# A change to a kernel

A Trainium2 kernel in Tile. Each change is traced through the code before it is run; then its result is given, and at the end why.

## The inputs

From the reference program:

~~~python
D_MODEL = 1024
BATCH = 1
SEQ = 1024
DEPTH = 2
HEAD_DIM = 64
N_HEADS = D_MODEL // HEAD_DIM
HEADS_A = 3 * N_HEADS // 8
HEADS_B = N_HEADS // 4
KV_HEADS_B = HEADS_B // 2
HEADS_C = N_HEADS - HEADS_A - HEADS_B
DILATED_PAIRS = ((128, 1), (512, 4), (2048, 16))
WINDOW_B = 128
MLSTM_CHUNK = 64
CONV_WIDTH = 5
FORGET_BIAS_LO = 3.0
FORGET_BIAS_HI = 6.0
N_BUCKETS = 32
REL_MAX_DIST = 1024
D_FF = -(-8 * D_MODEL // (3 * 256)) * 256
PLE_DIM = 256
EPS = 1e-6
NEG = -1e30
COL_SIZES = (HEADS_A * HEAD_DIM,) * 3 + (HEADS_B * HEAD_DIM, KV_HEADS_B * HEAD_DIM, KV_HEADS_B * HEAD_DIM) + (HEADS_C * HEAD_DIM,) * 4 + (4 * HEADS_C,)
D_IN = sum(COL_SIZES)
kernel_name = "hybrid_dilated_swa_mlstm_encoder"
_drawn_inputs = setup_inputs
def setup_inputs(seed: int = 0) -> dict:
    key = jax.random.key(seed)
    ks = jax.random.split(key, 16)
    f32 = jnp.float32
    def nrm(k, shape, s):
        return jax.random.normal(k, shape, f32) * s
    fb = jnp.linspace(FORGET_BIAS_LO, FORGET_BIAS_HI, HEADS_C, dtype=f32)
    zb = jnp.zeros((HEADS_C,), f32)
    return {
        'x': nrm(ks[0], (BATCH, SEQ, D_MODEL), 1.0),
        'p': nrm(ks[1], (DEPTH, BATCH, SEQ, PLE_DIM), 1.0),
        'rel_bias': nrm(ks[2], (N_BUCKETS, HEADS_A + HEADS_B), 0.2),
        'attn_norm': 1.0 + nrm(ks[3], (DEPTH, D_MODEL), 0.05),
        'w_in': nrm(ks[4], (DEPTH, D_MODEL, D_IN), D_MODEL ** -0.5),
        'qk_conv': nrm(ks[5], (DEPTH, CONV_WIDTH, 2 * HEADS_C * HEAD_DIM), CONV_WIDTH ** -0.5),
        'gate_bias': jnp.concatenate([zb, fb, zb, fb])[None] + nrm(ks[6], (DEPTH, 4 * HEADS_C), 0.1),
        'sink_logits': nrm(ks[7], (DEPTH, HEADS_B), 0.5),
        'mlstm_norm': 1.0 + nrm(ks[8], (DEPTH, HEADS_C * HEAD_DIM), 0.05),
        'w_out': nrm(ks[9], (DEPTH, D_MODEL, D_MODEL), D_MODEL ** -0.5),
        'ffn_norm': 1.0 + nrm(ks[10], (DEPTH, D_MODEL), 0.05),
        'w_up': nrm(ks[11], (DEPTH, D_MODEL, 2 * D_FF), D_MODEL ** -0.5),
        'w_down': nrm(ks[12], (DEPTH, D_FF, D_MODEL), D_FF ** -0.5),
        'ple_proj': nrm(ks[13], (DEPTH, PLE_DIM, D_MODEL), PLE_DIM ** -0.5),
        'ple_gate': nrm(ks[14], (DEPTH, D_MODEL, D_MODEL), D_MODEL ** -0.5),
        'final_norm': 1.0 + nrm(ks[15], (D_MODEL,), 0.05),
    }
def setup_inputs(seed=0):
    import zlib
    import numpy as np
    out = dict(_drawn_inputs(seed))
    spreads = {}
    factors = {'sink_logits': 64.0, 'rel_bias': 2.682}
    for name, (base, spread) in spreads.items():
        noise = np.random.default_rng([zlib.crc32(name.encode()), seed]).standard_normal(out[name].shape)
        drawn = base * np.exp(spread * noise) if base else spread * noise
        out[name] = __import__('jax').numpy.asarray(drawn.astype(out[name].dtype))
    for name, factor in factors.items():
        out[name] = (out[name] * factor).astype(out[name].dtype)
    return out
~~~

## The kernel

This version passes the check below. Parts that the changes do not touch are left out, as marked.

~~~python
import math
from contextlib import ExitStack
import numpy as np
import concourse.bass as bass
import concourse.tile as tile
from concourse import bacc as _bacc
from concourse import mybir
from concourse._compat import with_exitstack
from concourse.bass_utils import run_bass_kernel_spmd
from concourse.masks import make_identity
F32 = mybir.dt.float32
F32R = mybir.dt.float32r
AF = mybir.ActivationFunctionType
OP = mybir.AluOpType
AX = mybir.AxisListType
PSUM = bass.MemoryType.PSUM
DRAM = bass.MemoryType.DRAM
P = 128
S = 1024
D = 1024
DEPTH = 2
HD = 64
HA, HB, HC = 6, 4, 6
DFF = 2816
NFF = DFF // P
PLE = 256
NB = 32
EPS = 1e-6
NEG = -1e30
KT = D // P
NCH = S // P
GROUPS = ((64, 1, 1), (64, 4, 1), (128, 8, 2), (128, 1, 1))
FFN_CHUNKS = (8, 6, 6, 2)
NHEAD = 2
TAGS = {'pd': 'a', 'pn': 'a', 'psc': 'a', 'ppt': 'a', 'po': 'a', 'pk': 'a', 'pl': 'a', 'pss': 'a', 'psi': 'a', 'pso': 'a', 'pgc': 'a', 'a': 5, 's': 1}
NLATE = 2
NIN = 26
def ap_of(base, dims, offset):
    return bass.AP(base.tensor, base.offset + offset, dims)
def mix(*streams):
    live = [[0.0, i, g, rate] for i, (g, rate) in enumerate(streams)]
    now = 0.0
    while live:
        for s in sorted(live, key=lambda e: e[:2]):
            try:
                cost = next(s[2])
            except StopIteration:
                live.remove(s)
                break
            if cost is not None:
                now = max(now, s[0])
                s[0] += cost * s[3]
                break
            s[0] = max(s[0], now)
        else:
            raise RuntimeError("every stream waits for another")
def drain(g):
    for _ in g:
        pass
class Trunk:
    def __init__(self, ctx, tc, t):
        self.tc, self.nc, self.t = tc, tc.nc, t
        self.pinned = False
        self.tags = None
        ent = ctx.enter_context
        self.const = ent(tc.tile_pool(name="const", bufs=1))
        self.big = ent(tc.tile_pool(name="big", bufs=16))
        self.rhs = ent(tc.tile_pool(name="rhs", bufs=32))
        self.sm = ent(tc.tile_pool(name="sm", bufs=2))
        self.dram = ent(tc.tile_pool(name="dram", bufs=1, space=DRAM))
        self.att = None
        self.n = 0
        self.jobs = []
        self.njob = 0
        self.idma = 0
        self.isplit = 0
        self.wslot = self.slot
        self.beside = False
        self.weng = None
        self.spare = []
        self.ahead = 1
        self.raw = {}
        self.hl = {}
    def nm(self, s):
        self.n += 1
        return f"{s}{self.n}"
    def slot(self, s, dt=F32):
        return self.big.tile([P, S], dt, tag="s4", name=self.nm(s))
    def aslot(self, s, dt=F32):
        return self.att.tile([P, S], dt, tag="a4", name=self.nm(s), bufs=7)
    def half(self, s, dt=F32):
        return self.sm.tile([P, 512], dt, tag="s2", name=self.nm(s), bufs=10)
    def bank(self, s, tag="a"):
        if tag == "a" and self.tags:
            tag = self.tags.get(s, "s")
        return self.ps.tile([P, 512], F32, tag=tag, name=self.nm(s), bufs=(self.tags or {}).get(tag, 6 if tag == "a" else 2))
    def pairs(self, n, s, pool=None):
        pool = pool or self.rhs
        return [[tuple(pool.tile([P, 512], F32R, tag="hl", name=self.nm(s)) for _ in range(2)) for _ in range(2)]
                for _ in range(n)]
    def split(self, pair, src, cs=slice(0, 512), eng=None):
        nc = self.nc
        hi, lo = pair
        self.pin(nc.scalar.copy(hi[:, cs], src))
        self.pin((eng or nc.vector).tensor_tensor(lo[:, cs], src, hi.bitcast(F32)[:, cs], OP.subtract))
    def pin(self, ins):
        if self.pinned:
            self.tc.keep_in_program_order(ins)
    def plan(self, shape, *srcs):
        self.jobs.append((shape, srcs))
    def load(self, j):
        nc = self.nc
        while self.idma < len(self.jobs):
            shape, srcs = self.jobs[self.idma]
            if self.idma > j + (self.ahead if len(srcs) == 1 else 1):
                break
            n = math.prod(shape)
            ws = []
            for src in srcs:
                w = self.slot("wr")
                dst = w[:, :n]
                if len(shape) == 2:
                    dst = dst.rearrange("p (f c) -> p f c", f=shape[0])
                nc.sync.dma_start(dst, src)
                ws.append(w)
            self.raw[self.idma] = ws, n
            self.idma += 1
    def fetch(self, j, further=1):
        self.load(j)
        while self.isplit < len(self.jobs) and self.isplit <= j + further:
            if len(self.jobs[self.isplit][1]) > 1:
                break
            (w,), n = self.raw.pop(self.isplit)
            hl = self.wslot("wh", F32R), self.wslot("wl", F32R)
            self.split(hl, w[:, :n], slice(0, n), self.weng)
            self.hl[self.isplit] = hl
            self.isplit += 1
    def factors(self, j, skip=0):
        nc = self.nc
        self.load(j)
        (a, b), _ = self.raw.pop(j)
        self.isplit = j + 1
        ops = self.hl[j] = []
        lo, hi = slice(0, 512), slice(512, 1024)
        def put(src):
            w = self.slot("wf", F32R)
            ops.append((w[:, lo], w[:, hi]))
            self.split(ops[-1], src)
        for cs in (lo, hi)[skip:]:
            put(a[:, cs])
            yield
        s1, s2 = (self.fs.tile([P, 512], F32, tag="s", name=self.nm("s")) for _ in range(2))
        nc.gpsimd.tensor_tensor(s1, b[:, lo], b[:, hi], OP.add)
        nc.gpsimd.tensor_tensor(s2, s1, a[:, lo], OP.subtract)
        put(s2)
        yield
        put(s1)
        yield
        nc.gpsimd.tensor_tensor(s2, a[:, hi], s2, OP.subtract)
        put(s2)
        yield
        nc.gpsimd.tensor_tensor(s1, a[:, lo], b[:, lo], OP.subtract)
        put(s1)
        yield
        put(b[:, hi])
    def take(self, further=1):
        j = self.njob
        self.njob += 1
        self.fetch(j, further)
        return self.hl.pop(j)
    def product(self, hl, rhs, hf, ps, c0=0):
        nc = self.nc
        hi, lo = hl
        n = len(rhs)
        for k, r in enumerate(rhs):
            rh, rl = r[hf]
            ks = slice(c0 + k * P, c0 + k * P + P)
            nc.tensor.matmul(ps, hi[:, ks], rh, start=k == 0, stop=False)
            nc.tensor.matmul(ps, hi[:, ks], rl, start=False, stop=False)
            nc.tensor.matmul(ps, lo[:, ks], rh, start=False, stop=k == n - 1)
            if k < n - 1:
                yield 650.0
    def dense(self, rhs, halves, *evacs, after=(), tag="d"):
        hls = [self.take(int(e is evacs[-1] and len(evacs) == 1)) for e in evacs]
        steps, late = iter(after), []
        for hf in halves:
            for i, evac in enumerate(evacs):
                ps = self.bank("pd", "a" if self.r and after and (hf or i > 1) else tag)
                yield from self.product(hls[i], rhs, hf, ps)
                late.append((evac, hf, slice(hf * 512, hf * 512 + 512), ps))
                for step in next(steps, ()):
                    step()
                if not self.r or self.r[hf]:
                    for e, *args in late:
                        e(*args)
                    late.clear()
                yield 650.0
    def setup(self):
        nc, t, c = self.nc, self.t, self.const
        self.ident = c.tile([P, P], F32, name="ident")
        make_identity(nc, self.ident)
        one = self.half("one")[:, 0:P]
        nc.vector.memset(one, 1.0)
        self.ones = c.tile([P, P], F32R, name="ones")
        nc.vector.tensor_copy(self.ones, one)
        self.eps = c.tile([P, 1], F32, name="eps")
        nc.vector.memset(self.eps, EPS)
    def settings(self):
        nc, t, c = self.nc, self.t, self.const
        self.convw = c.tile([P, DEPTH, 6, 5], F32, name="convw")
        nc.sync.dma_start(self.convw, t["convw"])
        self.mnorm = c.tile([P, DEPTH, 3], F32, name="mnorm")
        nc.sync.dma_start(self.mnorm, t["mnorm"])
        nc.vector.tensor_scalar(self.mnorm, self.mnorm, 0.5, None, OP.mult)
        self.gbias = c.tile([64, DEPTH, 2], F32, name="gbias")
        nc.sync.dma_start(self.gbias, t["gbias"])
        self.sink = c.tile([P, DEPTH * HB], F32, name="sink")
        nc.sync.dma_start(self.sink, ap_of(t["sink"], [[0, P], [1, DEPTH * HB]], 0))
        self.nsink = c.tile([P, DEPTH * HB], F32, name="nsink")
        nc.vector.tensor_scalar(self.nsink, self.sink, -1.0, None, OP.mult)
    def tables(self):
        nc, t = self.nc, self.t
        n = 4 * (HA + HB)
        self.vecd = self.dram.tile([4, HA + HB, 512], F32, name="vecd")
        self.vrep = self.dram.tile([4, HA + HB, P, 512], F32, name="vrep")
        tb = self.att.tile([P, 3, 512], F32, tag="va", name=self.nm("tb"), bufs=2)
        rb, oh, mk = (tb[:, i] for i in range(3))
        tr = self.aslot("tr", F32R)
        ohr, rbr = tr[:, 0:512], tr[:, 512:]
        nc.sync.dma_start(oh, t["onehot"])
        nc.gpsimd.memset(rb[:, :n], 0.0)
        for g in range(4):
            nc.sync.dma_start(rb[g * NB : g * NB + NB, g * (HA + HB) : (g + 1) * (HA + HB)], t["rel_bias"])
        nc.sync.dma_start(mk[:n], t["bandmask"])
        nc.gpsimd.tensor_copy(ohr, oh)
        nc.vector.tensor_copy(rbr[:, :n], rb[:, :n])
        nc.vector.tensor_tensor(rbr[:, n : 2 * n], rb[:, :n], rbr[:, :n].bitcast(F32), OP.subtract)
        ps = self.bank("pv")
        for i in range(2):
            nc.tensor.matmul(ps[:n], rbr[:, i * n : i * n + n], ohr, start=i == 0, stop=i == 1)
        nc.vector.tensor_tensor(mk[:n], ps[:n], mk[:n], OP.add)
        nc.sync.dma_start(self.vecd.rearrange("g h c -> (g h) c"), mk[:n])
    def copies(self):
        nc = self.nc
        for g in range(4):
            h0, nh = (HA, HB) if g == 3 else (0, HA)
            nc.sync.dma_start(self.vrep[g, h0 : h0 + nh], ap_of(self.vecd, [[512, nh], [0, P], [1, 512]], (g * (HA + HB) + h0) * 512))
    def scratch(self):
        self.xd = self.dram.tile([KT, P, S], F32, name="xd")
        self.ud = self.dram.tile([3, S, HA * 66], F32, name="ud")
        self.yd = self.dram.tile([S, (HA + HC) * HD], F32, name="yd")
        self.sgd = self.dram.tile([3, P, S], F32, name="sgd")
        self.gd = self.dram.tile([NFF, P, S], F32, name="gd")
        self.md = self.dram.tile([64, S], F32, name="md")
        self.ad = self.dram.tile([64, NCH], F32, name="ad")
    def toeplitz(self, dst, g, h0, nh, width, shift, rows):
        src = ap_of(self.vrep, [[511, rows], [P * 512, nh], [1, width]], (g * (HA + HB) + h0) * P * 512 + shift)
        self.nc.sync.dma_start(dst, src)
    def squares(self, acc, xs, k):
        nc = self.nc
        a = acc[k % 2]
        if k < 2:
            nc.scalar.activation(a, xs, AF.Square)
        else:
            sq = self.half("sq")
            nc.scalar.activation(sq, xs, AF.Square)
            (nc.gpsimd if k in (2, 4) else nc.vector).tensor_tensor(a, a, sq, OP.add)
    def rsqrt(self, r, v, t, scale):
        nc = self.nc
        nc.scalar.activation(r, v, AF.Ln, scale=scale, bias=self.eps)
        nc.vector.tensor_scalar(t, v, -0.5 * scale, -0.5 * EPS, OP.mult, OP.add)
        nc.scalar.activation(r, r, AF.Exp, scale=-0.5)
        nc.vector.tensor_tensor(t, t, r, OP.mult)
        nc.vector.tensor_tensor(t, t, r, OP.mult)
        nc.vector.scalar_tensor_tensor(r, t, 1.5, r, OP.add, OP.mult)
    def logs(self):
        self.tc.keep_in_program_order(self.nc.scalar.preload_act_table_set("natural_log_exp_and_others"))
    def rstd(self, acc):
        nc = self.nc
        ps = self.bank("pn")
        for i, a in enumerate(acc):
            hl = self.half("ah", F32R), self.half("al", F32R)
            self.split(hl, a)
            nc.tensor.matmul(ps, self.ones, hl[0], start=i == 0, stop=False)
            nc.tensor.matmul(ps, self.ones, hl[1], start=False, stop=i == 1)
        r, t = self.half("rs"), self.half("rt")
        self.rsqrt(r, ps, t, 1.0 / D)
        return r
    def normalise(self, x, gi, acc, h, hf):
        return lambda: self.normed(x, gi, self.rstd(acc), h, hf)
    def normed(self, x, gi, r, h, hf):
        nc = self.nc
        cs = slice(hf * 512, hf * 512 + 512)
        for k in range(KT):
            y = self.half("ny")
            h[k][hf] = tuple(self.rhs.tile([P, 512], F32R, tag="hl", name=self.nm("h")) for _ in range(2))
            hi, lo = h[k][hf]
            nc.vector.scalar_tensor_tensor(y, x[k][:, cs], self.g[:, gi, k : k + 1], r, OP.mult, OP.mult)
            nc.scalar.copy(hi, y)
            if k % 2:
                nc.gpsimd.tensor_tensor(lo, y, hi.bitcast(F32), OP.subtract)
            else:
                nc.vector.tensor_tensor(lo, y, hi.bitcast(F32), OP.subtract)
    def ev_copy(self, dst, scale=None):
        nc = self.nc
        def f(hf, cs, ps):
            if self.r and self.beside:
                nc.scalar.copy(dst[:, cs], ps)
                nc.gpsimd.tensor_tensor(dst[:, cs], dst[:, cs], self.r[hf], OP.mult)
            elif self.r:
                nc.vector.scalar_tensor_tensor(dst[:, cs], ps, scale or 1.0, self.r[hf], OP.mult, OP.mult)
            elif scale is None:
                nc.scalar.copy(dst[:, cs], ps)
            else:
                nc.scalar.activation(dst[:, cs], ps, AF.Copy, scale=scale)
        return f
    def ev_parts(self, n, tls):
        def f(hf, cs, ps):
            s = 0.125 if n == "q" else 1.0
            if self.r:
                y = self.spare.pop() if self.spare else self.half("qk")
                self.nc.vector.scalar_tensor_tensor(y, ps, s, self.r[hf], OP.mult, OP.mult)
                ps, s = y, 1.0
            self.parts(n, tls, cs, ps, s)
        return f
    def parts(self, n, tls, cs, src, s=1.0):
        nc = self.nc
        heads = (slice(0, 64), slice(64, 128))
        for e, own in enumerate(heads):
            other = heads[1 - e]
            nc.scalar.activation(tls[e][own, cs], src[own], AF.Copy, scale=s)
            hi = tls[e][own, cs].bitcast(F32)
            lo = tls[2][own, cs] if n == "q" else tls[e][other, cs]
            if s == 1.0:
                nc.vector.tensor_tensor(lo, src[own], hi, OP.subtract)
            else:
                nc.vector.scalar_tensor_tensor(lo, src[own], s, hi, OP.mult, OP.subtract)
            if n == "q":
                nc.scalar.activation(tls[e][other, cs], src[own], AF.Copy, scale=s)
    def tokens(self, tl, g, T):
        if g == 0:
            return tl[:, T * P : T * P + P]
        if g == 1:
            return tl.rearrange("p (n r) -> p r n", r=4)[:, T // 2, (T % 2) * P : (T % 2) * P + P]
        return tl.rearrange("p (n r) -> p r n", r=8)[:, T, :]
    def values(self, vt, g, dst):
        nc = self.nc
        for i in range(2):
            ps = self.bank("pvt")
            for j in range(4):
                nc.tensor.transpose(ps[:, j * P : j * P + P], self.tokens(vt, g, 4 * i + j), self.ident)
            src = ps.rearrange("p (t h d) -> p t h d", t=4, h=2)
            if i:
                nc.scalar.copy(dst[:, 4:8, :, 0:64], src)
            else:
                nc.vector.tensor_copy(dst[:, 0:4, :, 0:64], src)
    def pipe(self, units, stages, lag):
        n = len(units)
        for i in range(n + lag[-1]):
            for s in range(len(stages) - 1, -1, -1):
                u = i - lag[s]
                if 0 <= u < n:
                    r = stages[s](units[u])
                    while r is None:
                        yield None
                        r = stages[s](units[u])
                    yield r
    def group_a(self, z):
        nc = self.nc
        units = [(p, g, T) for p in range(3) for g in range(3) for T in range(NCH)]
        st = {}
        def begin(p):
            va = self.att.tile([P, 3, NCH, 2, 65], F32, tag="va", name=self.nm("va"), bufs=2)
            nc.gpsimd.memset(va[:, :, :, :, 64:65], 1.0)
            vt = z.pop(("v", p))
            for g in range(3):
                self.values(vt, g, va[:, g])
            del vt
            b0, b1 = self.aslot("b"), self.aslot("b")
            self.toeplitz(b0[:, 0:512].rearrange("p (h w) -> p h w", h=2), 0, 2 * p, 2, 256, 191, P)
            bw = b0[:, 512:768].rearrange("p (h w) -> p h w", h=2)
            self.toeplitz(bw[0:64], 0, 2 * p, 2, P, 191, 64)
            self.toeplitz(bw[64:128], 0, 2 * p, 2, P, 255, 64)
            self.toeplitz(b0[:, 768:1024].rearrange("p (h w) -> p h w", h=2), 2, 2 * p, 2, P, 255, P)
            self.toeplitz(b1[:, :768].rearrange("p (h w) -> p h w", h=2), 1, 2 * p, 2, 384, 127, P)
            st["b", p], st["v", p] = (b0, b1), va
        def bias(p, g, T, e):
            b0, b1 = st["b", p]
            if g == 0:
                return b0[:, 512 + e * P : 640 + e * P] if T == 7 else b0[:, e * 256 : e * 256 + 256]
            if g == 1:
                o = e * 384 + (0 if T % 2 else P)
                return b1[:, o : o + 256]
            return b0[:, 768 + e * P : 896 + e * P]
        def score(u):
            p, g, T = u
            cost = 0.0
            if g == 0 and T == 0:
                if ("k", p) not in z:
                    return None
# ... lines 401 to 403 left out
            us = self.sm.tile([P, 2, 66], F32, tag="us", name=self.nm("us"), bufs=6)
            wide = P if g == 2 or (g == 0 and T == 7) else 256
            pss = [self.bank("psc") for _ in range(2)]
            for i in range(2):
                for e in range(2):
                    hp = slice(e * 64, e * 64 + 64) if i else slice(0, P)
                    qt, kt = q[2 if i else e][hp], k[e][hp]
                    o = pss[e][:, :wide]
                    fl = dict(start=i == 0, stop=i == 1)
                    if g == 0 and T == 7:
                        nc.tensor.matmul(o[0:64], qt[:, 960:1024], kt[:, 896:1024], **fl)
                        nc.tensor.matmul(o[64:128], qt[:, 0:64].bitcast(F32), kt[:, 0:128].bitcast(F32), **fl)
# ... lines 416 to 423 left out
            for e in range(2):
                w = slice(e * wide, e * wide + wide)
                nm = us[:, e, 65:66]
                nc.vector.tensor_tensor_reduce(pr[:, w], pss[e][:, :wide], bias(p, g, T, e), -1.0, 3e38, OP.add, OP.min, nm)
                nc.scalar.activation(pr[:, w], pr[:, w], AF.Exp, bias=nm, scale=-1.0)
            st[u] = (pr, wide, us)
            if g == 2 and T == NCH - 1:
                z.pop(("q", p)), z.pop(("k", p)), st.pop(("b", p))
            return cost + 3.4 * wide
        def flip(u):
            pr, wide, us = st[u]
            pt = self.bank("ppt")
            n = 2 * wide
            for b in range(n // P):
                nc.tensor.transpose(pt[:, b * P : b * P + P], pr[:, b * P : b * P + P], self.ident)
            pT = self.half("pT")
            nc.scalar.copy(pT[:, :wide], pt[:, :wide])
            nc.vector.tensor_copy(pT[:, wide:n], pt[:, wide:n])
            st[u] = (pT, wide, us)
            return 109.0 * (n // P)
        def weigh(u):
            p, g, T = u
            pT, wide, us = st.pop(u)
            va = st["v", p][:, g]
            po = self.bank("po")
            for e in range(2):
                o = po[:, e * 65 : e * 65 + 65]
                w0 = e * wide
                if g == 0 and T == 7:
                    nc.tensor.matmul(o[0:64], pT[:, w0 : w0 + 64], va[:, 7, e, :], start=True, stop=True)
                    nc.tensor.matmul(o[64:128], pT[:, w0 + 64 : w0 + 128], va[:, 0, e, :], start=True, stop=True)
                elif g == 2:
                    nc.tensor.matmul(o, pT[:, w0 : w0 + P], va[:, T, e, :], start=True, stop=True)
                else:
                    t0 = T if g == 0 else (T // 2) * 2
                    nc.tensor.matmul(o, pT[:, w0 : w0 + P], va[:, t0, e, :], start=True, stop=False)
                    nc.tensor.matmul(o, pT[:, w0 + P : w0 + 256], va[:, t0 + 1, e, :], start=False, stop=True)
            nc.vector.tensor_copy(us[:, :, 0:65], po[:, :130].rearrange("p (e d) -> p e d", e=2))
            flat = us.rearrange("p e d -> p (e d)")
            ud = self.ud[g][:, p * 132 : p * 132 + 132]
            if g == 0 and T < 7:
                nc.sync.dma_start(ud[64 + T * P : 192 + T * P], flat)
            elif g == 0:
# ... lines 467 to 470 left out
            else:
                nc.sync.dma_start(ud.rearrange("(n r) c -> r n c", r=8)[T], flat)
            if g == 2 and T == NCH - 1:
                st.pop(("v", p))
            return 213.0 * 2 * (wide // P)
        yield from self.pipe(units, (score, flip, weigh), (0, 2, 4))
    def combine_a(self):
        nc = self.nc
        def join(T, w, u):
            nc.vector.reciprocal(w[:, 3], u[:, :, 64])
            y = self.half("ya")
            nc.vector.tensor_tensor(y[:, :384].rearrange("p (h d) -> p h d", d=HD), u[:, :, 0:64],
                                    w[:, 3].unsqueeze(2).broadcast_to([P, HA, HD]), OP.mult)
            nc.sync.dma_start(self.yd[T * P : T * P + P, 0:384], y[:, :384])
        last = None
        for T in range(NCH):
# ... lines 487 to 492 left out
            w = self.sm.tile([P, 4, HA], F32, tag="w3", name=self.nm("w3"))
# ... lines 494 to 508 left out
    def group_b(self, li, z, yT):
# ... lines 510 to 512 left out
        def begin():
            n = NCH * 2 * 65
            tile = self.att.tile([P, 3 * n], F32, tag="va", name=self.nm("va"), bufs=2)
# ... lines 516 to 520 left out
            more = self.att.tile([P, 3, S], F32R, tag="va", name=self.nm("qk"), bufs=2)
# ... lines 522 to 532 left out
        def span(T):
            t0 = max(T - 1, 0)
            return t0, min(T + 2, NCH) - t0
        def score(u):
# ... lines 537 to 541 left out
            if h == 0:
                st["m", T] = self.sm.tile([P, HB], F32, tag="mb", name=self.nm("mb"), bufs=4)
# ... lines 544 to 546 left out
            n = nt * P
            ps = self.bank("psc")
            q, k = st["q"][h % 2], st["k"][h // 2]
            ts, ks = slice(T * P, T * P + P), slice(t0 * P, t0 * P + n)
# ... lines 551 to 559 left out
        def flip(u):
# ... lines 561 to 563 left out
            pr = st[u]
            pt = self.bank("ppt")
            for b in range(nt):
                nc.tensor.transpose(pt[:, b * P : b * P + P], pr[:, b * P : b * P + P], self.ident)
# ... lines 568 to 574 left out
        def weigh(u):
# ... lines 576 to 578 left out
            if h == 0:
                st["o", T] = self.bank("po")
            po = st["o", T]
            o = po[:, h * 65 : h * 65 + 65]
            for b in range(nt):
                nc.tensor.matmul(o, pT[:, b * P : b * P + P], st["v"][:, t0 + b, h // 2, :], start=b == 0, stop=b == nt - 1)
            if h == HB - 1:
                mb = st.pop(("m", T))
                nc.vector.tensor_tensor(mb, mb, self.sink[:, li * HB : li * HB + HB], OP.add)
                nc.scalar.activation(mb, mb, AF.Exp)
                pv = po[:, : HB * 65].rearrange("p (h d) -> p h d", d=65)
                nc.vector.tensor_tensor(mb, mb, pv[:, :, 64], OP.add)
                nc.vector.reciprocal(mb, mb)
                y = self.half("yb")
                nc.vector.tensor_tensor(y[:, :256].rearrange("p (h d) -> p h d", d=HD), pv[:, :, 0:64],
                                        mb.unsqueeze(2).broadcast_to([P, HB, HD]), OP.mult)
                st["y", T] = y
            return 213.0 * nt
        def turn(u):
# ... lines 598 to 600 left out
            y = st.pop(("y", T))
            pt = self.bank("pyt")
            for f in range(2):
                nc.tensor.transpose(pt[:, f * P : f * P + P], y[:, f * P : f * P + P], self.ident)
# ... lines 605 to 611 left out
    def turn(self, li, yT):
        nc = self.nc
        for i in range(2):
# ... lines 615 to 621 left out
            for f in range(6):
                if f >= 3:
                    sg = self.half("sg")
                    nc.sync.dma_start(sg, self.sgd[f - 3][:, i * 512 : i * 512 + 512])
                pt = self.bank("pyt")
                for j in range(4):
                    nc.tensor.transpose(pt[:, j * P : j * P + P], ys[j][:, f * P : f * P + P], self.ident)
# ... lines 629 to 648 left out
    def gates(self, li, ig, fg):
        nc = self.nc
        R = 64
# ... lines 652 to 669 left out
            def v(x):
                return x[rr] if st == 1 else x[rr, ::-1]
# ... lines 672 to 674 left out
        ex = self.sm.tile([64, 3, NCH], F32, tag="gex", name=self.nm("gex"), bufs=1)
# ... lines 676 to 697 left out
        self.cols = self.sm.tile([P, NCH, 4, 2, HC], F32, tag="cols", name=self.nm("cols"), bufs=1)
        for i, q in enumerate((q1, q2)):
            for n in range(2):
                ps = self.bank("pgc")
                for c in range(4):
                    nc.tensor.transpose(ps[:, c * P : c * P + P], q[:, (4 * n + c) * P : (4 * n + c) * P + P], self.ident)
# ... lines 704 to 707 left out
        self.alt = self.sm.tile([P, 2, 3, NCH], F32, tag="alt", name=self.nm("alt"), bufs=1)
# ... lines 709 to 711 left out
    def group_c(self, li, va, q, k):
        nc = self.nc
        cols = self.cols
        self.rc = self.sm.tile([P, NCH, HC], F32, tag="rc", name=self.nm("rc"), bufs=1)
        st = self.att.tile([P, NCH, 3, 2, 65], F32, tag="va", name=self.nm("cst"), bufs=2)
        nc.gpsimd.memset(st[:, 0, :, 0], 0.0)
        nc.gpsimd.memset(st[:, NCH - 1, :, 1], 0.0)
        def local(c, d):
            pk = self.bank("pk")
            for f in range(3):
                nc.tensor.transpose(pk[:, f * P : f * P + P], k[f][:, c * P : c * P + P], self.ident)
            ke = self.half("ke")
            nc.vector.tensor_tensor(ke[:, :384].rearrange("p (h d) -> p h d", d=HD), pk[:, :384].rearrange("p (h d) -> p h d", d=HD),
                                    cols[:, c, 1, d].unsqueeze(2).broadcast_to([P, HC, HD]), OP.mult)
            return ke
        def advance(c, d, ke):
            pl = self.bank("pl")
            for p in range(3):
                nc.tensor.matmul(pl[:, p * 130 : p * 130 + 130], ke[:, p * P : p * P + P],
                                 va[:, p, c].rearrange("p h d -> p (h d)"), start=True, stop=True)
            n = c + 1 - 2 * d
            new, old = st[:, n, :, d], st[:, c, :, d]
            nc.vector.tensor_tensor(new, old, self.alt[:, d, :, c : c + 1].broadcast_to([P, 3, 65]), OP.mult)
            pv = pl[:, :390].rearrange("p (a e x) -> p a e x", a=3, e=2)
            for o in range(2):
                hp = slice(o * 64, o * 64 + 64)
                nc.vector.tensor_tensor(new[hp], new[hp], pv[hp, :, o], OP.add)
        steps = [(c if d == 0 else NCH - 1 - c, d) for c in range(NCH - 1) for d in range(2)]
        pend = []
# ... lines 741 to 751 left out
        def decay(c):
            e = [self.aslot("ee")[:, : HC * P].rearrange("p (h t) -> p h t", t=P) for _ in range(2)]
            for d in range(2):
                sg = 1 - 2 * d
                nc.sync.dma_start(e[d], ap_of(self.md, [[0, P], [S, HC], [1, P]], 32 * d * S + c * P))
                nc.vector.tensor_tensor(e[d], e[d], cols[:, c, 2, d].unsqueeze(2).broadcast_to([P, HC, P]), OP.add)
                nc.gpsimd.affine_select(out=e[d], in_=e[d], pattern=[[0, HC], [sg, P]], compare_op=OP.is_ge, fill=NEG,
                                        base=0, channel_multiplier=-sg)
                nc.scalar.activation(e[d], e[d], AF.Exp)
            keep["e", c] = e
            return 1.0
        def score(c):
            e = keep["e", c]
            cs = slice(c * P, c * P + P)
            for i in range(2):
                ps = self.bank("pss")
                hp = slice(i * 64, i * 64 + 64)
                for j in range(3):
# ... lines 770 to 775 left out
            for i in range(2):
                ps = self.bank("psi")
                hp = slice(i * 64, i * 64 + 64)
                for j in range(3):
                    nc.tensor.matmul(ps[:, j * 130 : j * 130 + 130], q[j][hp, cs],
                                     st[hp, c, j].rearrange("p d x -> p (d x)"), start=True, stop=True)
                pv = ps[:, :390].rearrange("p (h d x) -> p h d x", h=3, d=2)
                for d in range(2):
                    nc.vector.scalar_tensor_tensor(it[:, i::2, d], pv[:, :, d], 1.0 / 32,
                                                   cols[:, c, 0, d, i::2].unsqueeze(2).broadcast_to([P, 3, 65]), OP.mult, OP.mult)
            keep["p", c] = it
            return 2600.0
        def weigh(c):
            pt, it = keep.pop(("e", c)), keep.pop(("p", c))
            for d in range(2):
                ps = self.bank("pso")
                for h in range(HC):
                    nc.tensor.matmul(ps[:, h * 65 : h * 65 + 65], pt[d][:, h], va[:, h // 2, c, h % 2, :], start=True, stop=True)
                nc.vector.tensor_tensor(it[:, :, d], it[:, :, d], ps[:, :390].rearrange("p (h x) -> p h x", h=HC), OP.add)
            den = self.sm.tile([P, HC, 2], F32, tag="den", name=self.nm("den"))
# ... lines 796 to 838 left out
    def mixers(self, li, h, after, yT, x):
        nc = self.nc
        hs = (0, 1)
        z = {}
        def plain(*names, new=self.slot, after=()):
            evs, tls = [], {}
            for n in names:
                if n[0] in ("q", "k") and len(n) == 2 and n != "kb":
                    tls[n] = [new("z", F32R) for _ in range(3 if n[0] == "q" else 2)]
                    evs.append(self.ev_parts(n[0], tls[n]))
                else:
                    tls[n] = new("z")
                    evs.append(self.ev_copy(tls[n], 0.125 if n[0] == "q" else None))
            yield from self.dense(h, hs, *evs, after=after)
            z.update(tls)
        if self.r:
            spare = self.att.tile([P, 4, 512], F32, tag="va", name=self.nm("qk"), bufs=2)
            self.spare = [spare[:, i] for i in range(4)]
        drain(plain(("v", 0), ("q", 0), ("k", 0), new=self.aslot, after=after))
        def project():
            ig, fg = self.slot("ig"), self.slot("fg")
            def evg(hf, cs, ps):
                for dst, p0 in ((ig, 0), (fg, 64)):
                    if self.r:
                        nc.vector.tensor_tensor(dst[0:64, cs], ps[p0 : p0 + 64], self.r[hf][p0 : p0 + 64], OP.mult)
                    else:
                        nc.scalar.copy(dst[0:64, cs], ps[p0 : p0 + 64])
# ... lines 866 to 868 left out
            for p in (1, 2):
                for n in "vqk":
                    yield from plain((n, p), new=self.aslot if p == 2 and n != "v" else self.slot)
            while ("q", 2) in z and ("v", 2) in z:
                yield None
            vc = self.att.tile([P, 3, NCH, 2, 65], F32, tag="va", name=self.nm("vc"), bufs=2)
# ... lines 875 to 890 left out
                def evo(hf, cs, ps):
                    if self.r:
                        nc.vector.tensor_tensor(tl[:, cs], ps, self.r[hf], OP.mult)
                        ps = tl[:, cs]
                    nc.scalar.activation(tl[:, cs], ps, AF.Tanh, scale=0.5)
                    nc.vector.tensor_scalar(tl[:, cs], tl[:, cs], 1.0, None, OP.add)
                    nc.sync.dma_start(self.sgd[j][:, cs], tl[:, cs])
# ... lines 898 to 902 left out
        def side():
            while "gates" not in z:
                yield None
            yield from self.gates(li, *z.pop("gates"))
            z["cols"] = True
            while "ua" not in z:
                yield None
            yield from self.combine_a()
        def attend():
            yield from self.group_a(z)
            z["ua"] = True
            while "qc" not in z or "cols" not in z:
                yield None
            yield from self.group_c(li, z["vc"], z["qc"], z["kc"])
            z["done"] = True
        mix((attend(), 0.85), (project(), 1.0), (side(), 1.0))
        for _ in range(KT):
            yT.append([tuple(self.rhs.tile([P, 512], F32R, tag="hl", name=self.nm("y")) for _ in range(2)) for _ in range(2)])
# ... lines 921 to 924 left out
        def stream(f):
            xt = self.slot("x")
            nc.sync.dma_start(xt, src[f])
            x.append(xt)
        def add(f, hf, ps):
            cs = slice(hf * 512, hf * 512 + 512)
            nc.vector.tensor_tensor(x[f][:, cs], x[f][:, cs], ps, OP.add)
        def rest(f, hf, acc):
            cs = slice(hf * 512, hf * 512 + 512)
            ps = self.bank("pd")
            yield from self.product(hl[f // 4], yT[6:], hf, ps, (f % 4) * 256)
            add(f, hf, ps)
            nc.sync.dma_start(self.xd[f][:, cs], x[f][:, cs])
            self.squares(acc, x[f][:, cs], f)
            yield 650.0
        def first():
# ... lines 941 to 950 left out
            def lates(hf):
                for i, w in enumerate(late):
                    ps = self.bank("pd", "d")
                    yield from self.product(w, yT[:6], hf, ps)
                    add(KT - NLATE + i, hf, ps)
                    yield 650.0
                    for _ in range(2):
                        if norm:
                            next(norm[0], None)
# ... lines 960 to 969 left out
    def layer(self, li, h, after):
        nc, t, tc = self.nc, self.t, self.tc
        yT, x = [], []
        with tc.tile_pool(name=f"att{li}", bufs=1) as self.att, tc.tile_pool(name=f"psa{li}", bufs=1, space=PSUM) as self.ps:
            self.tags = TAGS
            acc, rt, norm, rest = self.mixers(li, h, after, yT, x)
        self.tags = None
        with tc.tile_pool(name=f"psf{li}", bufs=1, space=PSUM) as self.ps:
# ... lines 978 to 985 left out
            with tc.tile_pool(name=f"fs{li}", bufs=2) as self.fs, tc.tile_pool(name=f"ffn{li}", bufs=24) as gp:
                return self.feed(li, x, acc, rt, gp, fill)
    def right(self, x, gi, r, rt, gp=None):
        nc = self.nc
        r = r()
        hf = int(gp is not None)
# ... lines 992 to 994 left out
        def put(name, src, k, pool=self.rhs, eng=nc.vector):
            hi, lo = (pool.tile([P, 512], F32R, tag="hl", name=self.nm("r")) for _ in range(2))
            nc.scalar.copy(hi, src)
            eng.tensor_tensor(lo, src, hi.bitcast(F32), OP.subtract)
            rt.setdefault(name, []).append((hi, lo))
        def norm(k):
            xs = x[k][:, cs]
            nc.vector.scalar_tensor_tensor(xs, xs, self.g[:, gi, k : k + 1], r, OP.mult, OP.mult)
# ... lines 1003 to 1028 left out
    def part(self, w, right):
        nc = self.nc
        hi, lo = w
        ps = self.bank("pd")
        for k, (rh, rl) in enumerate(right):
            ks = slice(k * P, k * P + P)
            nc.tensor.matmul(ps, hi[:, ks], rh, start=k == 0, stop=False)
            nc.tensor.matmul(ps, hi[:, ks], rl, start=False, stop=False)
            nc.tensor.matmul(ps, lo[:, ks], rh, start=False, stop=k == KT // 2 - 1)
        return ps
    def silu(self, g):
        self.tc.keep_in_program_order(self.nc.scalar.activation(g, g, AF.Silu))
    def head(self, ps):
        nc = self.nc
        g, u = self.half("g"), self.half("g")
        nc.scalar.copy(u, ps[0])
        nc.vector.tensor_tensor(g, u, ps[1], OP.add)
        return g, u
# ... lines 1047 to 1059 left out
        ps = self.part(ops[3], rt["t3"])
# ... lines 1061 to 1064 left out
        for hf, (g, t) in enumerate(((g0, u), (g1, v))):
# ... lines 1066 to 1068 left out
    def feed(self, li, x, acc, rt, gp, fill):
        nc, t = self.nc, self.t
        hs = (0, 1)
        j0, after = self.njob, None
        self.njob += NFF
        ps = [self.part(w, rt[n]) for w, n in zip(self.hl[j0], ("b11", "b21"))]
        r = self.rstd(acc)
        heads = [self.head(ps)]
        for f in range(1, 1 + NHEAD):
            ops = []
            for cs in (slice(0, 512), slice(512, 1024)):
                a, hi, lo = (gp.tile([P, 512], dt, tag="hl", name=self.nm("wf")) for dt in (F32, F32R, F32R))
# ... lines 1081 to 1101 left out
        def gather(f, pool, gs):
            g = self.pairs(1, "g", pool)[0]
            for hf in hs:
                gr = self.half("gr")
                nc.sync.dma_start(gr, self.gd[f][:, hf * 512 : hf * 512 + 512])
                self.split(g[hf], gr)
            gs.append(g)
# ... lines 1109 to 1122 left out
                    def ev(hf, cs, ps):
                        nc.vector.tensor_tensor(x[o][:, cs], x[o][:, cs], ps, OP.add)
# ... lines 1125 to 1143 left out
        for hf in hs:
            cs = slice(hf * 512, hf * 512 + 512)
            for o in range(KT):
                ps = self.bank("pd")
                drain(self.product(hl[o // 4], gs, hf, ps, (o % 4) * 256))
                nc.vector.tensor_tensor(x[o][:, cs], x[o][:, cs], ps, OP.add)
                xp[o][hf] = tuple(self.rhs.tile([P, 512], F32R, tag="hl", name=self.nm("xp")) for _ in range(2))
# ... lines 1151 to 1153 left out
        for hf in hs:
            acc = self.half("acc"), self.half("acc")
            cs = slice(hf * 512, hf * 512 + 512)
            for f in range(KT):
                pe = self.bank("pe")
                drain(self.product(pw[f // 4][(f // 2) % 2], pp, hf, pe, (f % 2) * 256))
                def ev(hf, cs, ps):
                    tg = self.half("tg")
                    nc.scalar.activation(tg, ps, AF.Tanh, scale=0.5)
                    if f == KT - 1:
                        self.logs()
                    nc.vector.scalar_tensor_tensor(tg, tg, 1.0, pe, OP.add, OP.mult)
                    nc.vector.scalar_tensor_tensor(x[f][:, cs], tg, 0.5, x[f][:, cs], OP.mult, OP.add)
                    self.squares(acc, x[f][:, cs], f)
                    if li < DEPTH - 1:
                        if hf:
                            nc.sync.dma_start(self.xd[f], x[f])
                drain(self.dense(xp, (hf,), ev))
            if li < DEPTH - 1:
                after = self.normalise(x, 2 * li + 2, acc, hn, hf)
                if hf == 0:
                    after()
                else:
                    after = [[after]]
            else:
                r = self.rstd(acc)
                for k in range(1, KT, 3):
                    nc.scalar.activation(x[k][:, cs], x[k][:, cs], AF.Copy, scale=self.g[:, 4, k : k + 1])
                for k in range(KT):
# ... lines 1183 to 1186 left out
                    nc.sync.dma_start(self.out[k, :, cs], x[k][:, cs])
        return hn, after
    def trunk(self, out):
        nc, t = self.nc, self.t
        self.out = out
        self.scratch()
        self.g = self.const.tile([P, 5, KT], F32, name="gains")
# ... lines 1194 to 1197 left out
        for hf in range(2):
# ... lines 1199 to 1206 left out
        def split(hf):
            cs = slice(hf * 512, hf * 512 + 512)
            last = None
            for k in range(KT):
# ... lines 1211 to 1214 left out
                h[k][hf] = tuple(self.rhs.tile([P, 512], F32R, tag="hl", name=self.nm("h")) for _ in range(2))
# ... lines 1216 to 1219 left out
        def scale(hf):
            acc = self.half("acc"), self.half("acc")
            for k in range(KT):
                self.squares(acc, x[k][:, hf * 512 : hf * 512 + 512], k)
            self.r[hf] = self.rstd(acc)
        self.pinned = True
        split(0)
        def free():
            x.clear()
            self.ahead = 2
        def unpin():
            self.pinned = False
        self.r = [None, None]
        after = [[unpin, lambda: split(1)], [], [self.logs], [lambda: scale(0)], [self.settings, self.tables, lambda: scale(1), free], [self.copies]]
        for li in range(DEPTH):
            h, after = self.layer(li, h, after)
            self.r = None
@with_exitstack
def trunk_kernel(ctx, tc, t, out):
    Trunk(ctx, tc, t).trunk(out)
def bucket_table():
# ... lines 1241 to 1244 left out
    for g, (half, dil, step) in enumerate(GROUPS):
        for rel in range(-255, 256):
            if abs(rel) > half or rel % step:
                continue
            n = abs(rel * dil)
# ... lines 1250 to 1254 left out
def lay_weight(w):
    l, kk, ff = w.shape
    return np.ascontiguousarray(
        w.reshape(l, kk // P, P, ff // P, P).transpose(0, 3, 2, 1, 4).reshape(l, ff // P, P, kk))
# ... lines 1259 to 1294 left out
def kernel(**inputs):
    arrays = layout(**inputs)
    nc = _bacc.Bacc("TRN2", target_bir_lowering=False, num_devices=1)
    t = {k: nc.dram_tensor(k, v.shape, mybir.dt.from_np(v.dtype), kind="ExternalInput").ap() for k, v in arrays.items()}
    out = nc.dram_tensor("out_0_dram", (KT, P, S), F32, kind="ExternalOutput").ap()
    with tile.TileContext(nc) as tc:
        trunk_kernel(tc, t, out)
    r = run_bass_kernel_spmd(nc, [arrays], core_ids=[0])
    y = np.asarray(r.results[0]["out_0_dram"])
    return np.ascontiguousarray(y.reshape(D, S).T).reshape(1, S, D)
~~~

## The check

Each version is built for the chip and then run in the instruction-level simulator with its race detector on. The run must end, and the outputs must be finite and agree with the reference within bounds. A version can fail by a data race, a semaphore race, a deadlock, NaN or inf, wrong values, a read of memory that it has not written, or a refusal by the build. The simulator fills memory that was never written with NaN and refuses most reads of bytes that still belong to an earlier tile. Tile gives a tile its slot at its first write; tiles of one tag take their slots in the order in which the code first writes them, while other ready work may be reordered; a deadlock over slots is found when the kernel is built. The race detector takes semaphore waits and drains, with what follows from them, as order. Queue order serves between TensorE's matmuls and transposes, except in the row-tile case below; on another engine it does not order a compute instruction's write after an earlier compute instruction's read, whatever the distance. It also counts as data races, when nothing orders them, two engines on one PSUM bank and 32-partition quadrant, reads included; two matmuls from different row tiles of one tiling mode into one bank and quadrant; and two Pool instructions in which different Q7 cores both read or both write the same 16 partitions, the cores being counted from each operand's start partition. A wait on an engine's compute instruction covers its earlier compute instructions. Most reads of SBUF or PSUM bytes last written under another tensor's name are refused, padding included.

## Change 1, to the kernel above

~~~diff
--- before.py
+++ after.py
@@ -32,7 +32,7 @@
 GROUPS = ((64, 1, 1), (64, 4, 1), (128, 8, 2), (128, 1, 1))
 FFN_CHUNKS = (8, 6, 6, 2)
 NHEAD = 2
-TAGS = {'pd': 'a', 'pn': 'a', 'psc': 'a', 'ppt': 'a', 'po': 'a', 'pk': 'a', 'pl': 'a', 'pss': 'a', 'psi': 'a', 'pso': 'a', 'pgc': 'a', 'a': 5, 's': 1}
+TAGS = {'pd': 'a', 'pn': 'a', 'psc': 'c', 'ppt': 'a', 'po': 'o', 'pk': 'a', 'pl': 'a', 'pss': 'c', 'psi': 'o', 'pso': 'o', 'pgc': 's', 'a': 2, 'c': 2, 'o': 1, 's': 1}
 NLATE = 2
 NIN = 26
 def ap_of(base, dims, offset):
~~~

### Trace

1. One hunk, one line: `TAGS`. `psc` and `pss` move from PSUM tag `a` to `c`; `po`, `psi`, `pso` move from `a` to `o`; `pgc` moves from `a` to `s`. Counts: `a` 5→2, `c` 2 (new), `o` 1 (new), `s` 1 as before. `pd`, `pn`, `ppt`, `pk`, `pl` stay on `a`. No shape or SBUF tile changes.

2. Space. `bank` allocates `[P, 512]` F32, which is 2 KiB per partition and so one bank, with `bufs=(self.tags or {}).get(tag, 6 if tag == "a" else 2)`. Tag `d` is not in the table and takes 2. Before: 5 + 1 + 2 = 8. After: 2 + 2 + 1 + 1 + 2 = 8. The Trainium skill gives PSUM 8 banks of 2 KiB per partition, so the pool fits exactly and there is no refusal for space.

3. New names. `self.tags.get(s, "s")` yields `c` and `o` only for names in the table, and each gets its own count. An unlisted name such as `pv`, `pvt` or `pyt` still goes to `s` with 1. No lookup fails.

4. Does anything hold more than two `a` banks at once? The first users in layer 0 are in `drain(plain(("v", 0), ("q", 0), ("k", 0), new=self.aslot, after=after))`. In `trunk`, `self.r = [None, None]`, a non-empty list and therefore true. `after` holds six step lists, also true. `dense` picks the bank by `"a" if self.r and after and (hf or i > 1) else tag`, with `tag="d"`.

5. The six trips of `dense`, with each step list run after its product:
   - hf 0, i 0 (v): tag `d`, bank 1. Step: `unpin`, `split(1)`. `self.r[0]` is None, so the evacuation is only appended to `late`.
   - hf 0, i 1 (q): `d`, bank 2. Step empty. Still held.
   - hf 0, i 2 (k): `a`, first slot. Step `self.logs`. Still held, as `self.r[0]` is None.
   - hf 1, i 0 (v): `a`, second slot. Step `scale(0)`.
   - hf 1, i 1 (q): `a`. Step includes `scale(1)`.
   - hf 1, i 2 (k): `a`. Step `self.copies`.

6. Inside `scale(0)`: `self.r[hf] = self.rstd(acc)`, and `rstd` begins with `ps = self.bank("pn")`. `'pn': 'a'` makes this the third tile of tag `a`, first written by `nc.tensor.matmul(ps, self.ones, hl[0], start=i == 0, stop=False)`. Both slots belong to the k product of half 0 and the v product of half 1.

7. Can one of those two be released before that write? The k bank of half 0 is last read by `ev_parts`: `scalar_tensor_tensor(y, ps, s, self.r[hf], OP.mult, OP.mult)`, whose operand is `self.r[0]`. That tile is written by `self.rsqrt(r, ps, t, 1.0 / D)`, which reads the `pn` bank. So the `pn` matmul needs a slot, the slot needs the k evacuation, the evacuation needs `self.r[0]`, and `self.r[0]` needs the `pn` matmul. The v bank of half 1 is no way out: its evacuation `ev_copy` multiplies by `self.r[1]`, whose own `pn` is a still later `a` tile.

8. Could the scheduler reorder around it? Tiles of one tag are first written in code order, so `pn` cannot pass the two products, and the evacuations truly read data made from `pn`. The test after `scale(0)` is `self.r[hf]` with hf 1, which is None, so nothing flushes there either.

9. Cross-check with 5 slots: k half 0, v half 1, `pn` 0, q half 1, `pn` 1 make exactly five `a` tiles before the first flush, after `scale(1)`. That explains the old count, and 2 is short.

10. The remaining places, briefly. In `group_a`, `score` takes two `psc` from `c` (2) and each is read by its own reduction. `weigh` takes one `po`, copied out by `tensor_copy`. In `group_b`, `po` stays open across the heads of one T; its interleaving lies partly in lines left out. The left-out parts of `trunk`, `split`, `mixers` and `layer` do not alter the printed bank choice in `dense` or `rstd`.

11. Weighing: the slot cycle at the first `pn` in layer 0 is certain on every schedule and is met while Tile allocates slots, before any run. Space and tag lookup close. The forecast is a deadlock found at build.

Verdict before the run: it deadlocks (chance of passing: 2 in 100).

### Result

The version deadlocked.

~~~text
DeadlockException: Deadlock detected!
Tile gex2536_13010 (needed by I-13011, InstMemset from kernel.py::677) is waiting for a slot of tag 'gex' of pool 'sm' (bufs=1); all of that tag's slots are held by gex221_1020.
Tile pn87_365 (needed by I-370, InstMatmult from kernel.py::284) is waiting for a slot of tag 'a' of pool 'psa0' (bufs=2); all of that tag's slots are held by pd77_292, pd78_318.
Tile pd135_610 (needed by I-611, InstMatmult from kernel.py::178) is waiting for a slot of tag 'd' of pool 'psa0' (bufs=2); all of that tag's slots are held by pd51_194, pd76_267.
Tile wl132_603 (needed by I-605, InstTensorTensor from kernel.py::105) is waiting for a slot of tag 's4' of pool 'big' (bufs=16); all of that tag's slots are held by wh131_602, wh46_184, wh49_190, wl47_185, wl50_191, wr129_598, wr130_600, wr48_188, x1_78, x2_79, x3_80, x4_81, x5_82, x6_83, x7_84, x8_85.
If the tiles on a line above must be live at the same time, raise bufs= for their tag or give some of them another tag.
  line 1300, in kernel: with tile.TileContext(nc) as tc:
~~~

## Trying a fix

Steps 6 and 7 found it: pn87_365, needed by I-370 at line 284, waits for tag 'a', whose two slots pd77_292 and pd78_318 hold. The repair must free pn from 'a', and evacuate half 0 before the next product.

~~~diff
--- before.py
+++ after.py
@@ -33,5 +33,5 @@
 FFN_CHUNKS = (8, 6, 6, 2)
 NHEAD = 2
-TAGS = {'pd': 'a', 'pn': 'a', 'psc': 'c', 'ppt': 'a', 'po': 'o', 'pk': 'a', 'pl': 'a', 'pss': 'c', 'psi': 'o', 'pso': 'o', 'pgc': 's', 'a': 2, 'c': 2, 'o': 1, 's': 1}
+TAGS = {'pd': 'a', 'pn': 's', 'psc': 'c', 'ppt': 'a', 'po': 'o', 'pk': 'a', 'pl': 'a', 'pss': 'c', 'psi': 'o', 'pso': 'o', 'pgc': 's', 'a': 2, 'c': 2, 'o': 1, 's': 1}
 NLATE = 2
 NIN = 26
@@ -191,8 +191,7 @@
                 for step in next(steps, ()):
                     step()
-                if not self.r or self.r[hf]:
-                    for e, *args in late:
-                        e(*args)
-                    late.clear()
+                while late and (not self.r or self.r[late[0][1]]):
+                    e, *args = late.pop(0)
+                    e(*args)
                 yield 650.0
     def setup(self):
~~~

With `pn` on `s`, `scale(0)` needs no `a` slot, and the new test then evacuates half 0 at once, so q of half 1 takes the slot of k. The second `pn` follows `pv` on `s`, each read before the next. Space stays at 8 banks. The risk is the single `s` bank, now shared by `pn`, `pv`, `pvt`, `pyt` and `pgc`, and left-out lines that may hold one across a yield; that seems unlikely. Chance of passing: 82 in 100.

The patched version passed the check.

The pass confirms that `pn` on `s`, with half 0 evacuated once `self.r[0]` exists, cures the fault; the patched version was not run on a chip. The split into `c` and `o` stays; `pn` gives up its place on `a` and shares the single `s` bank. "The repair must" says too much: neither hunk ran alone, and Tile may reorder ready evacuations. The forecast on left-out lines was a guess.

## Why change 1 failed

When all slots of a tag are held, one must free before the next tile of that tag can be written; the build deadlocks when each holder's evacuation awaits the result of that next tile, as k of half 0 does, or of a still later tile of the tag, as v of half 1 does. The rule comes from the check's slot order and the code. Before the change, the five slots of `a` left room for both `pn` tiles beside the held products.

On a chip. The build stops while the instructions are being ordered, so no program exists and nothing reaches a chip.

The trace in hindsight. The forecast was right, and step 7 decided it.

Step 9 is false in "That explains the old count": five tiles are allocated before the first flush, but `pn` of half 0 is released once `rsqrt` has read it. In code order k half 0, v half 1, q half 1 and `pn` half 1 are live together, so four slots would serve this phase (not run).

The doubt about interleaving in `group_b` is closed by the patched version: it passed with `o` at 1 and `c` at 2.

To carry over. When a tag loses buffers or gains tiles, list the tiles that hold its slots and what the last use of each waits for, and check that the tile producing that value, here `pn`, can get a slot without first freeing one whose last use awaits that tile or a still later tile of the tag.
